# A change to a kernel

A Trainium2 kernel in raw Bass. Each change is traced through the code before it is run; then its result is given, and at the end why.

## The inputs

From the reference program:

~~~python
D_MODEL = 1024
BATCH = 1
SEQ = 512
DEPTH = 2
N_MIXERS = 2
N_GLA_LAYERS = (DEPTH + 1) // 2
N_SWA_LAYERS = DEPTH // 2
GLA_HEADS = 4
GLA_DK = D_MODEL // 2
GLA_DV = D_MODEL
GLA_HK = GLA_DK // GLA_HEADS
GLA_HV = GLA_DV // GLA_HEADS
GLA_GATE_RANK = 16
GLA_GATE_NORMALIZER = 16.0
GLA_CHUNK = 64
GLA_IN = 2 * GLA_DK + 2 * GLA_DV + GLA_GATE_RANK
SWA_HEAD_DIM = 64
SWA_Q_HEADS = D_MODEL // SWA_HEAD_DIM
SWA_GROUP = 8
SWA_KV_HEADS = SWA_Q_HEADS // SWA_GROUP
SWA_WINDOW = 128
SWA_BLOCK = SWA_WINDOW
SWA_IN = (SWA_Q_HEADS + 2 * SWA_KV_HEADS) * SWA_HEAD_DIM
D_FF = 4 * D_MODEL
NORM_EPS = 1e-6
DEPTH_2 = 1
CONV_CH = D_MODEL
CONV_WIDTH = 31
N_HEADS = 16
HEAD_DIM = 64
ATTN_DIM = N_HEADS * HEAD_DIM
DILATION_GROUPS = ((128, 1), (512, 4), (2048, 16))
ATTN_BLOCK = 128
D_FF_2 = 2816
FFN_CONV_WIDTH = 3
EPS = 1e-6
SPLITS = (2 * CONV_CH, 2 * CONV_CH + ATTN_DIM, 2 * CONV_CH + 2 * ATTN_DIM, 2 * CONV_CH + 3 * ATTN_DIM)
_drawn_inputs = setup_inputs
def setup_inputs(seed=0):
    out = dict(first_inputs(seed))
    for name, value in second_inputs(seed + 1).items():
        if name != "x":
            out[name + "_2"] = value
    return out
def setup_inputs(seed=0):
    import zlib
    import numpy as np
    out = dict(_drawn_inputs(seed))
    spreads = {}
    factors = {'gla_b_gate_up': 8.0,
     'swa_sinks': 7.848,
     'gate_b_2': 8.0,
     'conv_b_2': 8.0,
     'conv_norm_g_2': 3.541,
     'q_norm_g_2': 8.0,
     'k_norm_g_2': 8.0,
     'ffn_conv_b_2': 7.807}
    for name, (base, spread) in spreads.items():
        noise = np.random.default_rng([zlib.crc32(name.encode()), seed]).standard_normal(out[name].shape)
        drawn = base * np.exp(spread * noise) if base else spread * noise
        out[name] = __import__('jax').numpy.asarray(drawn.astype(out[name].dtype))
    for name, factor in factors.items():
        out[name] = (out[name] * factor).astype(out[name].dtype)
    return out
~~~

## The kernel

This version passes the check below. Parts that the changes do not touch are left out, as marked.

~~~python
from contextlib import ExitStack
import numpy as np
import concourse.bass as bass
from concourse import mybir
from concourse.alu_op_type import AluOpType as A
F32 = mybir.dt.float32
F32R = mybir.dt.float32r
AF = mybir.ActivationFunctionType
AX = mybir.AxisListType
T = 512
D = 1024
DC = D // 128
DFF = 4096
FF2 = 2816
FC2 = FF2 // 128
RAW, SPLIT = 3, 4
FULL = slice(0, T)
# ... lines 18 to 24 stand in the diff
class Values:
    pass
def columns(table, sizes):
    at = 0
    for name, n in sizes:
        table[name] = (at, n)
        at += n
    return at
N_CONST = columns(CONST_AT, [
    ("ident", 128), ("ones", 128), ("blk", 128), ("cum", 128), ("glam", 128),
    ("swam", 256), ("dist", 512), ("logc", 512), ("eps", 1)])
N_PAR = columns(PAR_AT, [
    ("ln_mix_pre", 16), ("ln_mix_post", 16), ("ln_mlp_pre", 16), ("ln_mlp_post", 16),
    ("gla_g_norm", 2), ("swa_bq", 8), ("swa_bk", 1), ("swa_bv", 1), ("swa_b_out", 8),
    ("sinks", 16), ("norm1", 8), ("gate_b", 16), ("conv_w", 8 * 31), ("conv_b", 8),
    ("conv_norm", 8), ("qn", 1), ("kn", 1), ("norm2", 8), ("fcw", 44 * 3), ("fcb", 44)])
def constants():
    c = np.zeros((128, N_CONST), np.float32)
    def put(name, a):
        at, n = CONST_AT[name]
        c[:, at:at + n] = a
    p = np.arange(128)
    put("ident", np.eye(128))
    put("ones", 1.0)
    put("blk", p[:, None] // 64 == p[None, :] // 64)
    same = p[:, None] // 64 == p[None, :] // 64
    tri = same & (p[:, None] <= p[None, :])
    put("cum", tri / 16.0)
    put("glam", tri)
    j = np.arange(256)
    put("swam", np.where((j[None, :] > p[:, None]) & (j[None, :] <= p[:, None] + 128), 0.0, NEG))
    d = p[:, None] + 384 - np.arange(512)[None, :]
    put("dist", d)
    n = (d >= 0) * (1.0 * (d <= 128) + (d % 4 == 0) + (d % 16 == 0))
    put("logc", np.where(n > 0, np.log(np.maximum(n, 1.0)), NEG))
    put("eps", 1e-6)
# ... lines 61 to 63 left out
def put(job, eng, sem, fn, *after, by=1):
    waits = [m for m in after if m is not None]
    if eng in LAG and len(job.past[eng]) >= LAG[eng]:
        waits.append(job.past[eng][-LAG[eng]])
    job.count[sem] = job.count.get(sem, 0) + by
    job.todo[eng].append((waits, fn, sem, by))
    job.last[eng] = (sem, job.count[sem])
    job.past[eng].append(job.last[eng])
    return job.last[eng]
def quiet(job, eng, fn, *after):
    job.todo[eng].append(([m for m in after if m is not None], fn, None, 0))
def load(job, sem, out, in_, *after):
    return put(job, SP, sem, lambda e: e.dma_start(out, in_), *after, by=16)
def act(job, sem, out, in_, func, *after, **kw):
    return put(job, ACT, sem, lambda e: e.activation(out, in_, func, **kw), *after)
def tt(job, sem, out, a, b, op, *after):
    return put(job, DVE, sem, lambda e: e.tensor_tensor(out, a, b, op), *after)
def ptt(job, sem, out, a, b, op, *after):
    return put(job, POOL, sem, lambda e: e.tensor_tensor(out, a, b, op), *after)
def stt(job, sem, out, a, s, b, op0, op1, *after):
    return put(job, DVE, sem, lambda e: e.scalar_tensor_tensor(out, a, s, b, op0, op1), *after)
def ts(job, sem, out, a, s, op, *after):
    return put(job, DVE, sem, lambda e: e.tensor_scalar(out, a, s, None, op), *after)
# ... lines 87 to 97 left out
def memory(nc):
# ... lines 99 to 108 left out
    m.WR = place("WR", [128, RAW, 1024])
# ... lines 110 to 112 left out
    m.CONST = place("CONST", [128, N_CONST])
    m.PAR = place("PAR", [128, N_PAR])
# ... lines 115 to 118 left out
    m.DG = place("DG", [128, T])
    m.TMP = place("TMP", [128, 2, T])
    m.SMALL = place("SMALL", [128, 64])
# ... lines 122 to 124 left out
    m.HIDH = arena("HIDH", [128, 16, T], 0, F32R)
# ... lines 126 to 130 left out
    m.V = arena("V", [128, 4, D], 24)
# ... lines 132 to 135 left out
    m.GLR = arena("GLR", [33, T], 70)
# ... lines 137 to 151 left out
    m.AT2 = arena("AT2", [128, 2, T], 66)
    m.OL = arena("OL", [128, 8, T], 0, F32R)
    m.OH = arena("OH", [128, 8, T], 16, F32R)
# ... lines 155 to 159 left out
    m.ps = [nc.alloc_psum_tensor(f"ps{i}", [128, 512], F32) for i in range(8)]
    return m
def cst(m, name):
    at, n = CONST_AT[name]
    return m.CONST[:, at:at + n]
def par(m, name, a=0, n=None):
    at, size = PAR_AT[name]
    return m.PAR[:, at + a:at + a + (size if n is None else n)]
def begin(mem, d, order, until):
    job = Values()
    job.m, job.d, job.until = mem, d, until
    job.todo, job.past = [{e: [] for e in (ACT, DVE, POOL, PE, SP)} for _ in range(2)]
    job.count, job.last = {}, {}
    job.order, job.used, job.items = order, [], 0
    job.raw, job.wlo, job.unit = {}, {}, {}
    job.banks, job.cut_on = [0, 1, 2], DVE
    job.pending, job.taps, job.pace = [], [], 0
    job.clear = {b: None for b in range(8)}
    job.acc_read, job.dg_read, job.dg_made, job.tmp_read = [None] * 2, [None] * 2, [None] * 2, [None] * 2
    job.sq_read = [[None] * 2, [None] * 2]
    job.rs_read = job.rs2_read = None
    job.m_read = [None, None]
    job.hh_read = [None, None]
    job.x, job.h, job.mm = [[[None] * DC, [None] * DC] for _ in range(3)]
    job.acc, job.rs = [None, None], [None, None]
    job.rs_half = None
    return job
def fetch(job):
    u = len(job.raw)
    if job.order is None or u >= len(job.order):
        return
    w = job.order[u]
    job.raw[u] = load(job, f"raw{u % RAW}", job.m.WR[:, u % RAW, 0:w.n * 128], w.ap, job.wlo.get(u - RAW))
def cut(job):
    while job.order is not None:
# ... lines 195 to 198 left out
        raw, hi, lo = job.m.WR[:, u % RAW, 0:n], job.m.WH[:, u % SPLIT, 0:n], job.m.WL[:, u % SPLIT, 0:n]
        whi = act(job, "whi", hi, raw, AF.Copy, job.raw[u], job.unit.get(u - SPLIT))
        if job.cut_on == POOL:
            job.wlo[u] = ptt(job, "wlop", lo, raw, hi.bitcast(F32), A.subtract, whi)
        else:
            job.wlo[u] = tt(job, "wlo", lo, raw, hi.bitcast(F32), A.subtract, whi)
        fetch(job)
# ... lines 206 to 218 left out
def chunk_product(job, w, hi, lo, cols, b, c, *after):
    ps = job.m.ps[b][:, 0:cols.stop - cols.start]
# ... lines 221 to 224 left out
        e.matmul(ps, wh, xh, start=c == 0, stop=False)
        e.matmul(ps, wh, xl, start=False, stop=False)
        return e.matmul(ps, wl, xh, start=False, stop=c == w.n - 1)
    waits = [job.wlo.get(w.u), job.clear[b]] if c == 0 else []
    if c < w.n - 1:
        quiet(job, PE, go, *waits, *after)
        return None
    done = put(job, PE, "unit", go, *waits, *after)
    if cols.stop == T:
        job.unit[w.u] = done
    return done
def queue_product(job, item, evac, b=None):
    w, hi, lo, cols, marks = item
# ... lines 238 to 241 left out
        done = chunk_product(job, w, hi, lo, cols, b, c, *(marks(c) if marks else []))
    job.pending.append((evac, cols, b, done))
def more_taps(job):
    for _ in range(min(job.pace, len(job.taps))):
        job.taps.pop(0)()
def drain(job, keep=0):
    while len(job.pending) > keep:
        evac, cols, b, done = job.pending.pop(0)
        evac(cols, job.m.ps[b][:, 0:cols.stop - cols.start], done)
        job.clear[b] = ("ev", job.count["ev"])
def products(job, items, between=None):
    for i, (item, evac) in enumerate(items):
        queue_product(job, item, evac)
        drain(job, 1)
        more_taps(job)
# ... lines 257 to 259 left out
def on_h(job, w, cols=FULL, wait=False):
# ... lines 261 to 264 left out
def square(job, i, c, src, *after):
    cols = HALF[i]
    if c == 0:
        job.acc[i] = act(job, "sq0", job.m.ACC[:, cols], src, AF.Square, *after, job.acc_read[i])
        return
    s = c % 2
    sq = act(job, "sq", job.m.SQ[:, s, cols], src, AF.Square, *after, job.sq_read[i][s])
    job.acc[i] = ptt(job, "acc", job.m.ACC[:, cols], job.m.ACC[:, cols], job.m.SQ[:, s, cols], A.add, sq, job.acc[i])
    job.sq_read[i][s] = job.acc[i]
def sums(job, i):
    m = job.m
    ps, cols = m.ps[3], HALF[i]
    def count(e):
        for j in range(2):
            t = cols.start + j * 128
            x = e.matmul(ps[:, j:j + 1], m.ACC[:, t:t + 128], cst(m, "ones")[:, 0:1], start=True, stop=True)
        return x
    done = job.acc_read[i] = put(job, PE, "sums", count, job.acc[i], job.clear[3])
    r = m.SMALL[:, 2 * i:2 * i + 2]
    root = job.clear[3] = act(job, "root", r, ps[:, 0:2], AF.Sqrt, done, job.dg_made[i], bias=cst(m, "eps"), scale=1.0 / D)
    inv = put(job, DVE, "inv", lambda e: e.reciprocal(r, r), root)
    for j in range(2):
        t = cols.start + j * 128
        job.dg_made[i] = ts(job, "dg", m.DG[:, t:t + 128], cst(m, "ident"), r[:, j:j + 1], A.mult, inv, job.dg_read[i])
    return job.dg_made[i]
def spread(job, i, out, dg, after):
    m = job.m
    cols = HALF[i]
    ps = m.ps[3][:, cols]
    mm = put(job, PE, "spread", lambda e: e.matmul(ps, cst(m, "ones"), m.DG[:, cols], start=True, stop=True),
             dg, job.clear[3])
    job.dg_read[i] = mm
    job.clear[3] = act(job, "rs", out[:, cols], ps, AF.Copy, mm, after)
    return job.clear[3]
def pre(job, i, g, c):
    m = job.m
    cols, gc = HALF[i], g[:, c:c + 1]
    x = m.X[:, c, cols]
    hi = act(job, "hhi", m.HH[:, c, cols], x, AF.Copy, job.x[i][c], job.hh_read[i], scale=gc)
    job.h[i][c] = stt(job, "hlo", m.HL[:, c, cols], x, gc, m.HH[:, c, cols].bitcast(F32), A.mult, A.subtract,
                         hi, job.x[i][c])
    square(job, i, c, x)
def post(job, i, g, c, rs):
    m = job.m
    cols = HALF[i]
    mc, x = m.M[:, c, cols], m.X[:, c, cols]
    job.rs2_read = stt(job, "post", mc, mc, g[:, c:c + 1], m.RS2[:, cols], A.mult, A.mult, rs, job.mm[i][c])
    if c % 4 == 3:
        job.x[i][c] = job.m_read[1] = tt(job, "xv", x, x, mc, A.add, job.rs2_read)
    else:
        job.x[i][c] = job.m_read[0] = ptt(job, "x", x, x, mc, A.add, job.rs2_read)
def between(job, i, gpost, a, b, rs):
    for c in range(a, b):
        if gpost is not None:
            for k in ([0, 1, 2] if c == 0 else [c + 2]):
                if k < DC:
                    post(job, i, gpost, k, rs)
        pre(job, i, job.gpre, c)
def pre_sums(job, i):
    job.inv = sums(job, i)
def pre_spread(job, i):
    job.rs[i] = spread(job, i, job.m.RS, job.inv, job.rs_read)
def three(job, ws, hi, lo, cols, b, marks, evac, start=0, stop=DC):
# ... lines 328 to 332 left out
def four(job, ws, hi, lo, cols, b, b3, marks, evac, then=None):
# ... lines 334 to 342 left out
def ends(job, ws, hi, lo, marks, evac, gpost, second_half=None):
    drain(job)
    job.cut_on = DVE
# ... lines 346 to 350 left out
    job.items = 0
# ... lines 352 to 356 left out
        job.hh_read[0] = job.pending[-1][3]
    job.rs_half = None
    for j in range(4, 8):
        queue_product(job, (ws[j], hi, lo, HALF[1], None), evac(j))
        drain(job, 1)
        if j == 4 and gpost is not None:
            job.inv2 = sums(job, 0)
# ... lines 364 to 367 left out
def starts(job, ws, evac, gpost, begun):
    hi, lo = job.m.HH, job.m.HL
    rs = job.rs_half
    if job.pending:
        job.hh_read[1] = job.pending[-1][3]
# ... lines 373 to 377 left out
    if gpost is not None:
        job.inv2 = sums(job, 1)
    for c in range(begun, DC):
        between(job, 0, gpost, c, c + 1, rs)
        three(job, ws, hi, lo, HALF[0], 5, half[0], evac, c, c + 1)
    if gpost is not None:
        rs = spread(job, 1, job.m.RS2, job.inv2, job.rs2_read)
    between(job, 1, gpost, 0, 2, rs)
    queue_product(job, on_h(job, ws[3], HALF[0], True), evac(3), 4)
    pre_sums(job, 0)
    for c in range(2, DC):
        between(job, 1, gpost, c, c + 1, rs)
        three(job, ws, hi, lo, HALF[1], 0, half[1], evac, c - 2, c - 1)
        if c == 3:
            pre_spread(job, 0)
    three(job, ws, hi, lo, HALF[1], 0, half[1], evac, 6, 8)
    free_bank(job, 5)
    queue_product(job, on_h(job, ws[3], HALF[1], True), evac(3), 5)
    pre_sums(job, 1)
    drain(job, 4)
    job.items = 0
    queue_product(job, on_h(job, ws[4]), evac(4), 6)
    pre_spread(job, 1)
    drain(job, 1)
def emit(job):
    m, d = job.m, job.d
    load(job, "const", m.CONST[:, :], d["const"])
    const = load(job, "const", m.PAR[:, :], d["par"])
    fetch(job)
    for c in range(DC):
        job.x[0][c] = job.x[1][c] = load(job, f"x{c}", m.X[:, c, :], d["x"][:, c, :])
    job.wgu = load(job, "wgu", m.WGU[:, :], d["wgu"])
    for _ in range(RAW - 1):
        fetch(job)
    ready = put(job, DVE, "pads", lambda e: e.memset(m.GLR[32:33, :], 1.0), const)
    act(job, "b8", m.SMALL[:, 56:64], par(m, "swa_bq"), AF.Copy, const, scale=0.125)
    act(job, "b8", m.SMALL[:, 55:56], par(m, "qn"), AF.Copy, scale=0.125)
    gla_part(job)
    if job.until == ("mix", 0):
        return finish(job)
    mlp_part(job, 0, par(m, "ln_mix_post", 0, 8), par(m, "ln_mlp_post", 0, 8), par(m, "ln_mix_pre", 8, 8))
    swa_part(job, par(m, "ln_mlp_post", 0, 8))
    mlp_part(job, 1, par(m, "ln_mix_post", 8, 8), par(m, "ln_mlp_post", 8, 8), par(m, "norm1"))
    second_part(job, par(m, "ln_mlp_post", 8, 8))
    ffn_part(job)
    finish(job)
def finish(job):
    src = job.m.M if job.until else job.m.X
    marks = job.mm if job.until else job.x
    for c in range(DC):
        done = load(job, "out", job.d["out"][:, c, :], src[:, c, :], marks[0][c], marks[1][c])
    job.todo[SP].append(([done], None, None, 0))
def to_m(job, j, bias=None):
    def evac(cols, ps, done):
        m = job.m
        out = m.M[:, j, cols]
        if bias is None:
            t = put(job, DVE, "ev", lambda e: e.tensor_copy(out, ps), done, *job.m_read)
        else:
            t = ts(job, "ev", out, ps, bias[:, j:j + 1], A.add, done, *job.m_read)
# ... lines 438 to 444 left out
def gla_part(job):
    m = job.m
    ps = m.ps
    w = [weights(job.d["gla_in"][j]) for j in range(25)]
    job.gpre = par(m, "ln_mix_pre", 0, 8)
    kq = {}
    def evac(j):
        def f(cols, p, done):
            rs = job.rs[0 if cols.start == 0 else 1]
            also = job.rs[1] if cols == FULL else None
            if j == 0:
                job.glr = tt(job, "ev", m.GLR[0:32, cols], p[0:32, :], m.RS[0:32, cols], A.mult, done, rs)
            elif j <= 4:
                kq["k", j - 1] = tt(job, "ev", m.KI[:, j - 1, cols], p, m.RS[:, cols], A.mult, done, rs, also)
            else:
                kq["q", j - 5] = stt(job, "ev", m.Q[:, j - 5, cols], p, 128.0 ** -0.5, m.RS[:, cols], A.mult, A.mult,
                                       done, rs, also)
# ... lines 462 to 464 left out
    def gates():
        for t in range(4):
            z[t] = put(job, PE, "z", lambda e, t=t: e.matmul(
                ps[4 + t][:, :], m.GLR[0:33, t * 128:(t + 1) * 128], m.WGU[0:33, :], start=True, stop=True),
                job.glr, job.wgu, job.clear[4 + t])
    def log_gates():
        for t in range(4):
            act(job, "la0", m.LA[:, t, :], ps[4 + t][:, :], AF.Abs, z[t])
        for t in range(4):
            act(job, "la0", m.LA[:, t, :], m.LA[:, t, :], AF.Exp, scale=-1.0)
        for t in range(4):
            ln = act(job, "la0", m.LA[:, t, :], m.LA[:, t, :], AF.Ln, bias=1.0)
            job.la = stt(job, "la", m.LA[:, t, :], ps[4 + t][:, :], 0.0, m.LA[:, t, :], A.min, A.subtract, ln, z[t])
            job.clear[4 + t] = job.la
    products(job, [(on_h(job, w[j]), evac(j)) for j in range(5, 9)],
             {0: [gates], 1: [log_gates]})
    DEC = m.SMALL[:, 16:48].rearrange("p (h n) -> p h n", h=4)
    ke, e3_read = {}, [None]
    bc, e2, e1, e3 = m.SQ[:, 0, :], m.SQ[:, 1, :], m.ACC[:, :], m.DG[:, :]
    bcv, e3v = bc.rearrange("p (n c) -> p n c", n=8), e3.rearrange("p (n c) -> p n c", n=8)
    kend = {}
    def decays(h):
        b = 4 + h % 2
        def cum(e):
            for t in range(4):
                x = e.matmul(ps[b][:, t * 128:(t + 1) * 128], m.LA[:, t, h * 128:(h + 1) * 128], cst(m, "cum"),
                             start=True, stop=True)
            return x
        done = put(job, PE, "cum", cum, job.la, job.clear[b])
        a0 = act(job, "dec", bc, ps[b][:, :], AF.Copy, done, *job.sq_read[0], *job.sq_read[1])
        a1 = act(job, "dec", e1, ps[b][:, :], AF.Exp, *job.acc_read, kq["q", h])
        a2 = act(job, "dec", e2, ps[b][:, :], AF.Exp, scale=-1.0)
        job.clear[b] = a2
        job.dec = act(job, "dec", DEC[:, h, :], bcv[:, :, 63], AF.Exp)
        kq["q", h] = tt(job, "qd", m.Q[:, h, :], m.Q[:, h, :], e1, A.mult, a1)
        job.acc_read = [kq["q", h]] * 2
        d = tt(job, "qd", e3v, bcv[:, :, 63:64].broadcast_to((128, 8, 64)), bcv, A.subtract, a0, *job.dg_read)
        a3 = act(job, "dec", e3, e3, AF.Exp, d)
        job.sq_read = [[d, d], [d, d]]
        kend[h] = tt(job, "qd", e3, e3, m.KI[:, h, :], A.mult, a3)
        kq["k", h] = tt(job, "qd", m.KI[:, h, :], m.KI[:, h, :], e2, A.mult, a2, kend[h])
        job.sq_read = [[kq["k", h]] * 2, [kq["k", h]] * 2]
    def turn_k(h):
        def tr(e):
            for t in range(4):
                x = e.transpose(ps[6][:, t * 128:(t + 1) * 128], e3[:, t * 128:(t + 1) * 128], cst(m, "ident"))
            return x
        done = put(job, PE, "ket", tr, kend[h], job.clear[6])
        job.dg_read = [done, done]
        ke[h] = act(job, "ke", m.KET[:, h, :, :], ps[6][:, :].rearrange("p (t a) -> p t a", t=4), AF.Copy, done)
        job.clear[6] = ke[h]
    v = {}
    def evac_v(j):
        s = j % 2
        def f(cols, p, done):
            v[j] = tt(job, "ev", m.TMP[:, s, :], p, m.RS[:, :], A.mult, done, job.tmp_read[s])
        return f
    def turn_v(j):
        s = j % 2
        def tr(e):
            for t in range(4):
                x = e.transpose(ps[7][:, t * 128:(t + 1) * 128], m.TMP[:, s, t * 128:(t + 1) * 128], cst(m, "ident"))
            return x
        job.tmp_read[s] = put(job, PE, "vt", tr, v[j], job.clear[7])
        v[j] = job.clear[7] = act(job, "v", m.V[:, :, j * 128:(j + 1) * 128],
                                     ps[7][:, :].rearrange("p (t f) -> p t f", t=4), AF.Copy, job.tmp_read[s])
# ... lines 531 to 541 left out
    mask = cst(m, "glam").rearrange("p (h c) -> p h c", h=1).broadcast_to((128, 4, 128))
    at = m.DG[:, :]
    masked = {}
    def evac_g(j):
        s = j % 2
        def f(cols, p, done):
            a = tt(job, "ev", m.TMP[:, s, :], p, m.RS[:, :], A.mult, done, job.tmp_read[s])
            g[j] = job.tmp_read[s] = act(job, "g", m.G[:, j, :], m.TMP[:, s, :], AF.Silu, a)
        return f
    def scores(t):
# ... lines 552 to 556 left out
        done = put(job, PE, "att", att, kq["k", 3], kq["q", 3], job.clear[4])
        masked[t] = job.clear[4] = tt(job,
            "mask", at.rearrange("p (h c) -> p h c", h=4), ps[4][:, :].rearrange("p (h c) -> p h c", h=4), mask,
            A.mult, done, *job.dg_read)
    def intra(t):
# ... lines 562 to 569 left out
        done = put(job, PE, "intra", f, masked[t], v[7], job.clear[5], job.clear[6])
        job.dg_read = [done, done]
    def chunk(n):
        t, half = n // 2, n % 2
        rows = slice(64 * half, 64 * half + 64)
        if n:
# ... lines 576 to 583 left out
            used[n] = put(job, PE, "inter", inter, st[n - 1])
        if n < 7:
            for pair, b in ((0, 7), (1, 4)):
# ... lines 587 to 592 left out
                done = put(job, PE, "ds", ds, ke[3], v[7], job.clear[b])
                for k in range(2):
                    h = 2 * pair + k
                    if n == 0:
                        st[n] = put(job, DVE, "st", lambda e, h=h, b=b, k=k: e.tensor_copy(
                            m.ST[:, h, :], ps[b][:, k * 256:(k + 1) * 256]), done)
                    else:
                        st[n] = stt(job, "st", m.ST[:, h, :], m.ST[:, h, :], DEC[:, h, n:n + 1],
                                      ps[b][:, k * 256:(k + 1) * 256], A.mult, A.add, done, used[n], job.dec)
                job.clear[b] = st[n]
        if half:
            for k in range(2):
                o[t // 2] = job.clear[5 + k] = act(job,
                    "o", m.M[:, 4 * k:4 * k + 4, t * 128:(t + 1) * 128],
                    ps[5 + k][:, :].rearrange("p (f c) -> p f c", f=4), AF.Copy, used[n])
    y = [[None] * 8, [None] * 8]
    def o_norm(i):
        cols = HALF[i]
        sq = m.LA[:, :, :].rearrange("p a (b t) -> p (a b) t", b=2)
        a = {c: act(job, "sq", sq[:, c, :], m.M[:, c, cols], AF.Square, o[i], o_read[0]) for c in range(8)}
        banks = (3, 0 if i else 3)
        def logs(pair):
            b = banks[pair]
            def count(e):
                for h in range(2):
                    for f in range(2):
                        x = e.matmul(ps[b][:, 256 * h:256 * h + 256], cst(m, "ones"), sq[:, 4 * pair + 2 * h + f, :],
                                     start=f == 0, stop=f == 1)
                return x
            done = o_read[0] = put(job, PE, "sums", count, a[4 * pair + 3], job.clear[b])
            job.clear[b] = act(job, "oln", m.SQ[:, pair, :], ps[b][:, :], AF.Ln, done, job.sq_read[0][pair],
                               job.sq_read[1][pair], bias=cst(m, "eps"), scale=1.0 / 256)
        def roots(pair):
            r = act(job, "oex", m.SQ[:, pair, :], m.SQ[:, pair, :], AF.Exp, scale=-0.5)
            for h in range(2):
                for f in range(2):
                    mc = m.M[:, 4 * pair + 2 * h + f, cols]
                    normed[i, 4 * pair + 2 * h + f] = stt(
                        job, "on", mc, mc, par(m, "gla_g_norm", f, 1), m.SQ[:, pair, 256 * h:256 * h + 256], A.mult,
                        A.mult, r)
# ... lines 633 to 637 left out
    def o_cut(i, c):
        mc = m.M[:, c, HALF[i]]
        a = ptt(job, "og", mc, mc, m.G[:, c, HALF[i]], A.mult, g[c], normed[i, c])
        hi = act(job, "hhi", m.HH[:, c, HALF[i]], mc, AF.Copy, a, job.hh_read[i])
        job.h[i][c] = tt(job, "hlo", m.HL[:, c, HALF[i]], mc, m.HH[:, c, HALF[i]].bitcast(F32), A.subtract, hi, a)
# ... lines 643 to 654 left out
    job.rs_read = job.last[DVE]
    job.hh_read = [job.unit[w[24].u]] * 2
# ... lines 657 to 663 left out
        job.m_read = [job.h[1][7], None]
    job.gpre = par(m, "ln_mlp_pre", 0, 8)
    ends(job, wo, m.HH, m.HL, lambda i: (lambda c: [job.h[i][c]]), lambda j: to_m(job, j), par(m, "ln_mix_post", 0, 8), second_half)
def mlp_part(job, layer, gpost, gend, gnext):
    m = job.m
    wu = [weights(job.d[f"up{layer}"][j]) for j in range(32)]
    wd = [[weights(job.d[f"down{layer}"][o, j]) for j in range(8)] for o in range(4)]
    hid = [[None] * 32, [None] * 32]
    rt_read, down = [None, None], [None] * 4
    def evac_up(i):
        s, r = i % 16, i % 2
# ... lines 675 to 682 stand in the diff
                if HALF[k].start < cols.stop and cols.start < HALF[k].stop:
                    hid[k][i] = lo
        return f
    def up(a, b):
        products(job, [(on_h(job, wu[i]), evac_up(i)) for i in range(a, b)])
    def evac_down(o):
        def of(j):
            def f(cols, p, done):
                out = m.M[:, j, cols]
                if o == 0:
                    t = put(job, DVE, "ev", lambda e: e.tensor_copy(out, p), done, *job.m_read)
# ... lines 694 to 699 left out
    def octet(o):
        s = 8 * (o % 2)
        return (m.HIDH[:, s:s + 8, :], m.HIDL[:, s:s + 8, :], lambda c: [hid[0][8 * o + c], hid[1][8 * o + c]])
    def down_all(o):
        hi, lo, marks = octet(o)
        products(job, [((wd[o][j], hi, lo, FULL, marks if j == 0 else None), evac_down(o)(j)) for j in range(8)])
        down[o] = job.unit[wd[o][7].u]
# ... lines 707 to 713 left out
    job.rs_read = job.last[DVE]
    job.hh_read = [job.unit[wu[31].u]] * 2
    down_all(2)
    job.gpre = gnext
    ends(job, wd[3], *octet(3), evac_down(3), gend)
def swa_part(job, gpost):
    m = job.m
    ps = m.ps
    w = [weights(job.d["swa_in"][j]) for j in range(10)]
    kv, qq, tv = {}, {}, {}
    bq8 = m.SMALL[:, 56:64]
    def evac(j):
        s = j % 2
        def f(cols, p, done):
            tmp = m.TMP[:, s, cols]
            if j != 1:
                a = tt(job, "ev", tmp, p, m.RS[:, cols], A.mult, done, job.rs[0], job.rs[1], job.tmp_read[s])
            if j == 0:
                kv["k"] = job.tmp_read[s] = act(job, "wk", m.WK[:, cols], tmp, AF.Identity, a, bias=par(m, "swa_bk"))
            elif j == 1:
                a = tt(job, "ev", m.WQ[:, 7, cols], p, m.RS[:, cols], A.mult, done, job.rs[0], job.rs[1])
                kv["v"] = act(job, "wv0", m.WQ[:, 7, cols], m.WQ[:, 7, cols], AF.Identity, a, bias=par(m, "swa_bv"))
            else:
                qq[j - 2] = job.tmp_read[s] = act(job, "wq", m.WQ[:, j - 2, cols], tmp, AF.Identity, a,
                                                     kv["turned"] if j == 9 else None, bias=bq8[:, j - 2:j - 1], scale=0.125)
        return f
    starts(job, w, evac, gpost, 4)
    job.cut_on = POOL
    def turn_v(e):
        for t in range(4):
            x = e.transpose(ps[7][:, t * 128:(t + 1) * 128], m.WQ[:, 7, t * 128:(t + 1) * 128], cst(m, "ident"))
        return x
    kv["turned"] = put(job, PE, "wvt", turn_v, kv["v"], job.clear[7])
    kv["v"] = job.clear[7] = act(job, "wv", m.WV[:, :, :], ps[7][:, :].rearrange("p (t f) -> p t f", t=4), AF.Copy,
                                 kv["turned"])
    out = {}
    def done_o(c, p, done, stage):
        if stage == 0:
            out[c] = act(job, "woh", m.WOH[:, c, :], p[:, :], AF.Copy, done)
        else:
            out[c] = tt(job, "wol", m.WOL[:, c, :], p[:, :], m.WOH[:, c, :].bitcast(F32), A.subtract, out[c])
        return out[c]
    score, expo, weigh, turn, out_of, end = attention(
        job, P=m.PW, PT=[m.PTW[:, 0:384], m.PTW[:, 384:896], m.PTW[:, 896:1280], m.PTW[:, 1280:1792]], slots=3,
        q=lambda i, b: m.WQ[64 * (i % 2):64 * (i % 2) + 64, i // 2, b * 128:(b + 1) * 128],
        k=lambda i, k0, n: m.WK[64 * (i % 2):64 * (i % 2) + 64, k0:k0 + n],
        v=lambda i, s: m.WV[:, s, 64 * (i % 2):64 * (i % 2) + 64],
        keys=lambda b: ((b - 1) * 128, 256) if b else (0, 128),
        groups=[[0, 1], [2, 3]], score_banks=[4, 5], turn_banks=[6, 3], out_banks=[7, 2],
        bias=lambda i, b: cst(m, "swam")[:, 0 if b else 128:256],
        have=lambda i: [qq[i // 2], kv["k"]], have_bias=lambda i: None, have_v=lambda i: kv["v"],
        sink=lambda i: par(m, "sinks", 8 * (i % 2) + i // 2, 1), done=done_o)
    def step(i):
        if 0 <= i - 4 < 16:
            end(i - 4, 0)
        if 0 <= i - 2 < 16:
            weigh(i - 2)
        if i < 16:
            score(i)
        if 0 <= i - 4 < 16:
            end(i - 4, 1)
        if 0 <= i - 2 < 16:
            turn(i - 2)
        if i < 16:
            expo(i)
# ... lines 779 to 781 left out
    job.banks = [0, 1]
# ... lines 783 to 787 left out
    job.banks = [0, 1, 2]
    job.rs_read = job.last[DVE]
    job.hh_read = [job.unit[w[9].u]] * 2
    wo = [weights(job.d["swa_out"][j]) for j in range(8)]
    bo = par(m, "swa_b_out")
    job.gpre = par(m, "ln_mlp_pre", 8, 8)
    ends(job, wo, m.WOH, m.WOL, lambda c: [out[c]], lambda j: to_m(job, j, bo), par(m, "ln_mix_post", 8, 8))
def second_part(job, gpost):
    m = job.m
    ps = m.ps
    w = [weights(job.d["in2"][j]) for j in range(56)]
    pad = put(job, DVE, "pads", lambda e: e.memset(m.AP[:, :, 0:30], 0.0), job.unit[job.used[-1].u])
    conv = [pad] * 8
    have_a = {}
    def tap(c, k):
        def go():
            src, wk = m.AP[:, c, k:k + T], par(m, "conv_w", c * 31 + k, 1)
            if k == 0:
                conv[c] = act(job, "tap0", m.M[:, c, :], src, AF.Identity, have_a[c], *m_read, scale=wk,
                                bias=par(m, "conv_b", c, 1))
            else:
                conv[c] = stt(job, "tap", m.M[:, c, :], src, wk, m.M[:, c, :], A.mult, A.add, conv[c], have_a[c])
        return go
    def tap_squares(c):
        def go():
            for i in range(2):
                square(job, i, c, m.M[:, c, HALF[i]], conv[c])
        return go
    def evac_glu(j):
        c, g = j // 2, j % 2
        def f(cols, p, done):
            a = tt(job, "ev", m.AT2[:, g, cols], p, m.RS[:, cols], A.mult, done, job.rs[0], job.rs[1], at2[g])
            if not g:
                have_a["v", c] = put(job, POOL, "av", lambda e: e.tensor_copy(
                    m.AP[:, c, 30 + cols.start:30 + cols.stop], m.AT2[:, 0, cols]), a, pad)
                at2[0] = have_a["v", c]
                return
            b = act(job, "sig", m.AT2[:, 1, cols], m.AT2[:, 1, cols], AF.Sigmoid, a)
            av = m.AP[:, c, 30 + cols.start:30 + cols.stop]
            have_a[c] = at2[1] = ptt(job, "a", av, av, m.AT2[:, 1, cols], A.mult, b)
            if cols.stop == T:
                if c % 2:
                    for k in range(31):
                        job.taps += [tap(c - 1, k), tap(c, k)]
                        if k == 5 and c > 1:
                            job.taps += [tap_squares(c - 3), tap_squares(c - 2)]
                if c == 7:
                    job.taps += [tap_squares(6), tap_squares(7)]
        return f
    at2 = [None, None]
    glu = [w[8 * (j % 2) + j // 2] for j in range(16)]
    starts(job, glu, evac_glu, gpost, 4)
    job.cut_on = POOL
    m_read = list(job.m_read)
    job.pace = 4
    products(job, [(on_h(job, glu[j]), evac_glu(j)) for j in range(5, 16)])
# ... lines 844 to 846 left out
    def evac_qk(c, j):
        i = c % 2
        def f(cols, p, done):
            dst = (m.Q2, m.K2)[j][:, i, :]
            qk[c, j] = tt(job, "ev", dst, p, m.RS[:, :], A.mult, done, qk_read.get(c - 2))
            qk["sq", j] = act(job, "qksq", m.AT2[:, j, :], dst, AF.Square, qk[c, j], at2[j])
        return f
    def norm_qk(c):
        for j, b in ((0, 3), (1, 6)):
            sq = m.AT2[:, j, :]
            t = put(job, PE, "blk", lambda e, sq=sq, b=b: e.matmul(ps[b][:, :], cst(m, "blk"), sq, start=True, stop=True),
                    qk["sq", j], job.clear[b])
            job.clear[b] = act(job, "qkln", sq, ps[b][:, :], AF.Ln, t, bias=cst(m, "eps"), scale=1.0 / 64)
        for j in range(2):
            dst, sq = (m.Q2, m.K2)[j][:, c % 2, :], m.AT2[:, j, :]
            t = act(job, "qkex", sq, sq, AF.Exp, scale=-0.5)
            g = m.SMALL[:, 55:56] if j == 0 else par(m, "kn")
            qk[c, j] = at2[j] = stt(job, "qk", dst, dst, g, sq, A.mult, A.mult, t)
    def evac_v(c):
        def f(cols, p, done):
            v0[c] = tt(job, "ev", m.TMP[:, 0, :], p, m.RS[:, :], A.mult, done, job.tmp_read[0])
        return f
    def turn_v(c):
        def tr(e):
            for t in range(4):
                x = e.transpose(ps[6][:, t * 128:(t + 1) * 128], m.TMP[:, 0, t * 128:(t + 1) * 128], cst(m, "ident"))
            return x
        job.tmp_read[0] = put(job, PE, "v2t", tr, v0[c], job.clear[6])
        v[c] = job.clear[6] = act(job, "v2", m.V2[:, c % 3, :, :], ps[6][:, :].rearrange("p (t f) -> p t f", t=4),
                                     AF.Copy, job.tmp_read[0], v_read.get(c - 3))
    def done_o(c, p, done, stage):
        o[c] = act(job, "o2", m.O[:, c, :], p[:, :], AF.Copy, done)
        return o[c]
    score_head, expo, weigh, turn, put_out, end = attention(
        job, P=m.P, PT=[m.PT[:, r, :] for r in range(4)], slots=2,
# ... lines 882 to 885 left out
        out_banks=[7], bias=lambda i, b: m.BI[:, 512 - 128 * (b + 1):512],
        have=lambda i: [qk[i // 2, 0], qk[i // 2, 1]], have_bias=lambda i: bi[i], have_v=lambda i: v[i // 2], sink=None, done=done_o)
    def score(i):
        bi[i] = stt(job, "bi", m.BI[:, :], cst(m, "dist"), -sl[i], cst(m, "logc"), A.mult, A.add)
# ... lines 890 to 895 left out
    def evac_gate(j):
        s, b = 1, j % 8
        out = (m.GA, m.GB)[j // 8][:, b, :]
        def f(cols, p, done):
            a = tt(job, "ev", m.TMP[:, s, :], p, m.RS[:, :], A.mult, done, job.tmp_read[s])
            gate[j] = job.tmp_read[s] = act(job, "gate", out, m.TMP[:, s, :], AF.Sigmoid, a, v_read[7],
                                               bias=par(m, "gate_b", j, 1))
        return f
    drain(job)
    job.banks = [0, 1]
    job.pace = 5
    def heads(i):
        if i >= 1:
            weigh(i - 1)
        score(i)
        expo(i)
        out(i - 2)
        if i >= 1:
            turn(i - 1)
        more_taps(job)
    for c in range(8):
        queue_product(job, on_h(job, w[16 + c]), evac_qk(c, 0))
        drain(job, 1)
        if c:
            turn_v(c - 1)
            heads(2 * c - 2)
        queue_product(job, on_h(job, w[24 + c]), evac_qk(c, 1))
        drain(job, 1)
        if c:
            heads(2 * c - 1)
        queue_product(job, on_h(job, w[32 + c]), evac_v(c))
        drain(job, 1)
        norm_qk(c)
        more_taps(job)
    queue_product(job, on_h(job, w[40]), evac_gate(0))
    drain(job, 1)
    turn_v(7)
    heads(14)
    queue_product(job, on_h(job, w[41]), evac_gate(1))
    heads(15)
    weigh(15)
    out(14)
    turn(15)
    out(15)
    job.banks = [0, 1, 2]
    job.items = 2
    job.pace = 6
# ... lines 943 to 945 left out
    oh, ch, y = {}, {}, {}
    for c in range(8):
        hi = act(job, "hhi", m.HH[:, c, :], m.O[:, c, :], AF.Copy, o[c], hh_read)
        oh[c] = tt(job, "hlo", m.HL[:, c, :], m.O[:, c, :], m.HH[:, c, :].bitcast(F32), A.subtract, hi, o[c])
# ... lines 950 to 952 left out
    def evac_b(j):
        def f(cols, p, done):
            gb[j] = tt(job, "ev", m.GB[:, j, :], p, m.GB[:, j, :], A.mult, done, gate[8 + j])
        return f
    rs = {}
    def conv_sums(i):
        rs["inv", i] = sums(job, i)
    def conv_spread(i):
        rs[i] = spread(job, i, m.RS2, rs["inv", i], job.rs2_read)
    def conv_out(c):
        if c < 8:
            s = c % 2
# ... lines 965 to 972 stand in the diff
                                             m.OH[:, c - 1, :].bitcast(F32), A.subtract, rs["hi", c - 1])
    def all_taps():
        job.pace = 0
        while job.taps:
            job.taps.pop(0)()
    job.items = 0
    four(job, wa, m.HH, m.HL, FULL, 0, 4, lambda c: [oh[c]], evac_b)
    all_taps()
    drain(job, 1)
    conv_sums(0)
    conv_sums(1)
    products(job, [((wa[j], m.HH, m.HL, FULL, None), evac_b(j)) for j in range(4, 8)],
             {0: [lambda: conv_spread(0), lambda: conv_spread(1)],
              **{1 + k: [lambda k=k: [conv_out(c) for c in range(3 * k, 3 * k + 3)]] for k in range(3)}})
    drain(job)
    job.rs2_read = ch[7]
    hh_read = job.unit[wa[7].u]
    def evac_y(j):
        s = j % 2
        def f(cols, p, done):
            tmp = m.TMP[:, s, :]
            a = tt(job, "ev", tmp, p, m.GA[:, j, :], A.mult, done, gate[j], job.tmp_read[s])
            a = tt(job, "y", tmp, tmp, m.GB[:, j, :], A.add, a)
            hi = act(job, "hhi", m.HH[:, j, :], tmp, AF.Copy, a, hh_read)
            y[j] = job.tmp_read[s] = tt(job, "hlo", m.HL[:, j, :], tmp, m.HH[:, j, :].bitcast(F32), A.subtract, hi)
        return f
    four(job, wc, m.OH, m.OL, FULL, 0, 4, lambda c: [ch[c]], evac_y)
    job.items = 0
    drain(job, 1)
    products(job, [((wc[j], m.OH, m.OL, FULL, None), evac_y(j)) for j in range(4, 8)])
    drain(job)
    job.rs_read = job.last[DVE]
    wo = [weights(job.d["out2"][j]) for j in range(8)]
    job.gpre = par(m, "norm2")
# ... lines 1007 to 1015 left out
def ffn_part(job):
# ... lines 1017 to 1020 left out
    pad = put(job, DVE, "pads", lambda e: e.memset(m.UP[:, :, 0:2], 0.0))
    hid = [[None] * FC2, [None] * FC2]
    down = [None] * 3
    val = {}
    def evac_up(u):
        i, g = u // 2, u % 2
        ch, slot = i + FC2 * g, 2 * (i % 2) + g
        tap = lambda k: par(m, "fcw", ch * 3 + k, 1)
        def f(cols, p, done):
            a, b = cols.start, cols.stop
            buf = m.UP[:, slot, :]
            tmp = m.VAL[:, i % 2, cols] if g == 0 else m.TMP[:, i % 2, cols]
            t = tt(job, "ev", buf[:, 2 + a:2 + b], p, m.RS[:, cols], A.mult, done, job.rs[0], job.rs[1])
            t = act(job, "up", tmp, buf[:, 2 + a:2 + b], AF.Identity, t, pad, job.tmp_read[i % 2],
                      scale=tap(2), bias=par(m, "fcb", ch, 1))
            for k in (1, 0):
                t = stt(job, "uc", tmp, buf[:, k + a:k + b], tap(k), tmp, A.mult, A.add, t)
# ... lines 1038 to 1040 left out
            t = act(job, "silu", tmp, tmp, AF.Silu, t)
            t = tt(job, "uc", tmp, tmp, m.VAL[:, i % 2, cols], A.mult, t)
            hi = act(job, "hidh", m.HIDH[:, s, cols], tmp, AF.Copy, t, down[i // 8 - 2] if i >= 16 else None)
            lo = tt(job, "hidl", m.HIDL[:, s, cols], tmp, m.HIDH[:, s, cols].bitcast(F32), A.subtract, hi)
# ... lines 1045 to 1050 left out
        products(job, [(on_h(job, wu[u]), evac_up(u)) for u in range(a, b)])
    def down_all(o):
# ... lines 1053 to 1055 left out
        products(job, [((wd[o][j], m.HIDH[:, s:s + n, :], m.HIDL[:, s:s + n, :], FULL, marks if j == 0 else None),
                   to_x(job, j)) for j in range(8)])
        down[o] = job.unit[wd[o][7].u]
    starts(job, wu, evac_up, None, 4)
    job.cut_on = POOL
# ... lines 1061 to 1066 left out
def attention(job, P, PT, slots, q, k, v, keys, groups, score_banks, turn_banks, out_banks, bias, have, have_bias, have_v, sink, done):
    m = job.m
    span, place, size = {}, {}, 0
    for blk in range(4):
        span[blk] = keys(blk)
        place[blk] = size
        size += span[blk][1]
    peak, summed, ready, turned, pt_done, pt_read, out_done = {}, {}, {}, {}, {}, {}, {}
    widths = [sum(span[blk][1] for blk in group) for group in groups]
    many = len(groups)
    dg = m.DG[:, :].rearrange("p (b t) -> p b t", b=4)
    def score(i):
        s = i % slots
        st = m.STAT[:, i % 4, :]
        for g, group in enumerate(groups):
            ps = m.ps[score_banks[g]]
            def go(e, group=group, ps=ps):
                at = 0
                for blk in group:
                    k0, n = span[blk]
                    x = e.matmul(ps[:, at:at + n], q(i, blk), k(i, k0, n), start=True, stop=True)
                    at += n
                return x
            last = put(job, PE, "score", go, *(have(i) if g == 0 else []), job.clear[score_banks[g]])
            at = 0
            for blk in group:
                n = span[blk][1]
                p = P[:, s, place[blk]:place[blk] + n]
                d = put(job, DVE, "smax", lambda e, at=at, n=n, blk=blk, ps=ps, p=p: e.tensor_tensor_reduce(
                    out=p, in0=ps[:, at:at + n], in1=bias(i, blk), scale=1.0, scalar=NEG, op0=A.add, op1=A.max,
                    accum_out=st[:, blk:blk + 1]), last, turned.get(i - slots),
                        have_bias(i))
                at += n
            job.clear[score_banks[g]] = d
        nm, sm = st[:, 4:8], st[:, 8:12]
        if sink:
            d = put(job, DVE, "nmax", lambda e: e.tensor_scalar(nm, st[:, 0:4], sink(i), -1.0, A.max, A.mult), d)
        else:
            d = ts(job, "nmax", nm, st[:, 0:4], -1.0, A.mult, d)
        peak[i] = d
        return last
    def expo(i):
        s = i % slots
        st = m.STAT[:, i % 4, :]
        nm, sm = st[:, 4:8], st[:, 8:12]
        for blk in range(4):
            p = P[:, s, place[blk]:place[blk] + span[blk][1]]
            a = act(job, "exp", p, p, AF.Exp, peak[i], bias=nm[:, blk:blk + 1], accum_out=sm[:, blk:blk + 1])
        if sink:
            a = act(job, "exp", st[:, 12:16], nm, AF.Exp, bias=sink(i))
        summed[i] = a
    def weigh(i):
        st = m.STAT[:, i % 4, :]
        sm, inv, a = st[:, 8:12], st[:, 16:20], summed[i]
        if sink:
            a = tt(job, "den", sm, sm, st[:, 12:16], A.add, a)
        d = put(job, DVE, "den", lambda e: e.reciprocal(inv, sm), a)
        ready[i] = ptt(job, "diag", dg, cst(m, "ident").rearrange("p (b t) -> p b t", b=1).broadcast_to((128, 4, 128)),
               inv.rearrange("p (b t) -> p b t", t=1).broadcast_to((128, 4, 128)), A.mult, d, *job.dg_read)
    def turn(i):
        s = i % slots
        for g, group in enumerate(groups):
            b = turn_banks[g]
            def go(e, group=group, b=b):
                at = 0
                for blk in group:
                    for j in range(span[blk][1] // 128):
                        x = e.matmul(m.ps[b][:, at:at + 128],
                                     P[:, s, place[blk] + j * 128:place[blk] + j * 128 + 128], dg[:, blk, :],
# ... lines 1136 to 1138 left out
            turned[i] = put(job, PE, "turn", go, ready[i], job.clear[b])
            r = (many * i + g) % 4
            pt_done[i, g] = job.clear[b] = act(job, "pt", PT[r][:, 0:widths[g]], m.ps[b][:, 0:widths[g]], AF.Copy,
                                               turned[i], pt_read.get(r))
        job.dg_read = [turned[i]] * 2
    def out(i):
        half = 64 * (i % 2)
        b = out_banks[i // 2 % len(out_banks)]
        for g, group in enumerate(groups):
            r = (many * i + g) % 4
            def go(e, group=group, r=r):
                at = 0
                for blk in group:
                    k0, n = span[blk]
                    for j in range(n // 128):
                        x = e.matmul(m.ps[b][half:half + 64, blk * 128:(blk + 1) * 128], v(i, k0 // 128 + j),
# ... lines 1155 to 1157 left out
            pt_read[r] = o = put(job, PE, "pv", go, pt_done[i, g], have_v(i), job.clear[b] if half == 0 else None)
        out_done[i] = o
        return o
    def end(i, stage=0):
        if i % 2:
            b = out_banks[i // 2 % len(out_banks)]
            job.clear[b] = done(i // 2, m.ps[b], out_done[i], stage)
    return score, expo, weigh, turn, out, end
def program(nc, d, until=None):
# ... lines 1167 to 1169 left out
    job = begin(mem, d, [weights(w.ap, w.n) for w in found.used], until)
    emit(job)
    with ExitStack() as ctx:
        sems = {s: ctx.enter_context(nc.semaphore(f"s_{s}")) for s in job.count}
        block = ctx.enter_context(nc.Block())
        @block.sync
        def _(e):
            play(job, SP, e, sems)
        @block.tensor
        def _(e):
            play(job, PE, e, sems)
        @block.scalar
        def _(e):
            play(job, ACT, e, sems)
        @block.vector
        def _(e):
            play(job, DVE, e, sems)
        @block.gpsimd
        def _(e):
            play(job, POOL, e, sems)
# ... lines 1190 to 1199 left out
def layout(i):
    a = {k: np.asarray(v) for k, v in i.items()}
    L = {"const": constants()}
    L["x"] = np.ascontiguousarray(a["x"][0].T.reshape(DC, 128, T).transpose(1, 0, 2))
    wi = a["gla_w_in"][0]
    wi = np.concatenate([wi[:, 3072:3088], np.zeros((D, 112), wi.dtype), wi[:, 512:1024], wi[:, 0:512],
# ... lines 1206 to 1212 left out
    for l in range(2):
        L[f"up{l}"] = tiles(a["mlp_w_up"][l])[:, 0]
        L[f"down{l}"] = np.ascontiguousarray(tiles(a["mlp_w_down"][l]).transpose(1, 0, 2, 3))
# ... lines 1216 to 1225 left out
    par = np.zeros((128, N_PAR), np.float32)
    def put(name, v):
        at, n = PAR_AT[name]
        par[:, at:at + n] = v
# ... lines 1230 to 1262 left out
~~~

## The check

Each version is built for the chip and then run in the instruction-level simulator with its race detector on. The run must end, and the outputs must be finite and agree with the reference within bounds. A version can fail by a data race, a semaphore race, a deadlock, NaN or inf, wrong values, a read of memory that it has not written, or a refusal by the build. The simulator fills memory that was never written with NaN and refuses most reads of bytes that still belong to an earlier tile. The race detector takes semaphore waits and drains, with what follows from them, as order. Queue order serves between TensorE's matmuls and transposes, except in the row-tile case below; on another engine it does not order a compute instruction's write after an earlier compute instruction's read, whatever the distance. It also counts as data races, when nothing orders them, two engines on one PSUM bank and 32-partition quadrant, reads included; two matmuls from different row tiles of one tiling mode into one bank and quadrant; and two Pool instructions in which different Q7 cores both read or both write the same 16 partitions, the cores being counted from each operand's start partition. A wait on an engine's compute instruction covers its earlier compute instructions. Most reads of SBUF or PSUM bytes last written under another tensor's name are refused, padding included.

## Change 1, to the kernel above

~~~diff
--- before.py
+++ after.py
@@ -18,7 +18,7 @@
 HALF = (slice(0, T // 2), slice(T // 2, T))
 ACT, DVE, POOL, PE, SP = "act", "dve", "pool", "pe", "sp"
 NEG = -1.0e30
-LAG = {ACT: 1, DVE: 2, POOL: 1}
+LAG = {ACT: 2, DVE: 2, POOL: 2}
 KB = 1024
 CONST_AT = {}
 PAR_AT = {}
@@ -675,8 +675,8 @@
         def f(cols, p, done):
             buf = m.RT[:, r, cols]
             a = stt(job, "ev", buf, p, 0.0, m.RS[:, cols], A.max, A.mult, done, job.rs[0], job.rs[1], rt_read[r])
-            act(job, "sqr", buf, buf, AF.Square, a)
-            hi = act(job, "hidh", m.HIDH[:, s, cols], buf, AF.Copy, down[i // 8 - 2] if i >= 16 else None)
+            a = act(job, "sqr", buf, buf, AF.Square, a)
+            hi = act(job, "hidh", m.HIDH[:, s, cols], buf, AF.Copy, a, down[i // 8 - 2] if i >= 16 else None)
             lo = tt(job, "hidl", m.HIDL[:, s, cols], buf, m.HIDH[:, s, cols].bitcast(F32), A.subtract, hi)
             rt_read[r] = lo
             for k in range(2):
@@ -965,8 +965,8 @@
             tmp = m.TMP[:, s, :]
             a = stt(job, "cn", tmp, m.M[:, c, :], par(m, "conv_norm", c, 1), m.RS2[:, :], A.mult, A.mult, rs[0], rs[1],
                     job.tmp_read[s])
-            act(job, "silu", tmp, tmp, AF.Silu, a)
-            rs["hi", c] = act(job, "oh", m.OH[:, c, :], tmp, AF.Copy, conv[7])
+            a = act(job, "silu", tmp, tmp, AF.Silu, a)
+            rs["hi", c] = act(job, "oh", m.OH[:, c, :], tmp, AF.Copy, a, conv[7])
         if c:
             s = (c - 1) % 2
             ch[c - 1] = job.tmp_read[s] = tt(job, "ol", m.OL[:, c - 1, :], m.TMP[:, s, :],
~~~

### Trace

1. Hunks in order.
   - `LAG` goes from ACT 1, POOL 1 to ACT 2, POOL 2. It touches every instruction issued through `put` on those queues, and no buffers or shapes.
   - `evac_up` in `mlp_part`: the "sqr" mark is kept and given to "hidh" (buffers RT, HIDH).
   - `conv_out`: the "silu" mark is kept and given to "oh" (buffers TMP, OH).

2. What `LAG` does. `waits.append(job.past[eng][-LAG[eng]])` made every ACT and POOL instruction wait for the one just before it. At 2 it waits for the one before that, which covers all earlier ones. So each neighbouring pair on ACT or POOL that shares bytes, with a write among them, now needs its own mark. Queue order does not serve outside TensorE under the check. The Trainium skill's Bass-independent pages agree in spirit: the DVE page says the DRAIN does not make a same-engine read-after-write safe.

3. Hunk 2. "sqr" writes `buf`, and "hidh" reads it as the next ACT instruction. Its waits now hold `a`, the sqr mark. "hidl" waits `hi`, which is later than sqr. Closed.

4. Hunk 3. "silu" writes `tmp`, and "oh" now waits `a` and `conv[7]`. "ol" waits `rs["hi", c - 1]`. Closed.

5. Other ACT neighbours.
   - `log_gates`: Abs, Exp and Ln on one `t` lie four apart. Closed by lag 2.
   - `decays`: a0 writes bc, then a1, a2, then "dec" reads bc. At "dec" past[-2] is a1, which covers a0. The next head's a0 overwrites bc after "dec" and a3, so past[-2] is at least "dec". Closed.
   - `norm_qk`: the order is qkln0, qkln1, qkex0, qkex1. qkex0 waits qkln0 and qkex1 waits qkln1. Closed.
   - `expo`: the four "exp" take distinct P columns and distinct `sm` columns. The sink "exp" reads `nm`, which DVE made, and `peak[i]` is waited on earlier. Closed.
   - `o_norm`: "oex" reads what "oln" wrote. The order of `logs` and `roots` stands in left-out lines 633 to 637, so this stays open.

6. POOL neighbours.
   - "acc" reads and writes ACC and carries `job.acc[i]` explicitly. Closed.
   - "x" updates take separate chunks `c`.
   - "wlop" waits `whi`, which waits `job.unit.get(u - SPLIT)`. Closed.
   - "diag" waits `*job.dg_read`, and the PE turn behind it waited for the previous diag. Closed.
   - "og" handles separate chunks.

7. POOL in `evac_glu`. For even j, "av" is a `tensor_copy` on POOL that writes `m.AP[:, c, 30 + cols.start:30 + cols.stop]`. For odd j, `ptt(job, "a", av, av, m.AT2[:, 1, cols], A.mult, b)` reads and rewrites the same bytes on POOL. Its only explicit mark is `b`, the sigmoid. Does something order "av" before "a"?
   - `b` waits the odd ev. That ev waits `done`, `job.rs[0]`, `job.rs[1]` and `at2[1]`.
   - `at2[1]` is None or an earlier "a"; "av" goes into `at2[0]`, which only the next even ev reads.
   - The lag waits of ACT and DVE point at their own earlier work. The nearest DVE one is the even ev or other DVE work, none of which waits for "av". So no chain passes through "av".

8. Does another POOL instruction stand between them, so that past[-2] is "av"?
   - In the later `products` for j = 5 to 15, `job.cut_on = POOL` and a cut for a following weight can fall between two evacuations, which may give the order "av", "wlop", "a". That would be covered, though the cut lines are partly left out.
   - In `starts`, `ends` has set `job.cut_on = DVE`. Its tail queues item 4 with `queue_product(job, on_h(job, ws[4]), evac(4), 6)`, runs `pre_spread` (PE and ACT only), then `drain(job, 1)`.
   - Eight half-products are queued in all: items 0, 1, 2, 3 for each half. `drain(job, 4)` leaves at most the second half's four, item 4 makes five, and `drain(job, 1)` pops items 0, 1, 2, 3 of HALF[1] one after another.
   - `drain` itself emits nothing on POOL beyond `evac`, and `more_taps` is not called there.

9. By hand for that drain. POOL gets av(c=0), a(c=0), av(c=1), a(c=1), all on columns 256 to 511. At a(c=0), past[-1] is av(c=0) and past[-2] is an older instruction. At a(c=1), past[-2] is a(c=0). Neither waits for its "av". This is a read after write and a write after write on AP, across all 128 partitions, unordered. Before the change past[-1] supplied the wait. The Trainium skill's GPSIMD page says completion does not hold back the next Pool instruction; the same cores own these partitions here, but the check counts only waits and drains as order.

10. Weighing. Lag 2 adds no wait that could form a cycle: every mark still points backwards. The instructions and spaces are unchanged, so build and memory rules are not touched. The two repaired ACT pairs hold, but the POOL pair "av" then "a" was left relying on lag 1, and the printed tail of `starts` makes it adjacent on every schedule. The unseen `o_norm` order is only a possible second fault. The forecast is a data race on AP in `second_part`.

Verdict before the run: it fails with a data race (chance of passing: 6 in 100).

### Result

The version failed with a data race.

~~~text
RaceCondition: Single-core race (core 0)
READ(AP_85) without proper synchronization with prior op WRITE(AP_85) which is Pool instruction #217, but this READ is only synchronized with Pool instructions through #216.
Prior Instruction I-25013 :  PL TensorCopy wait:S[s_acc]>=125 out=[dt.float32@AP_85_set+30:[[4336, 128], [1, 256]]] in=[dt.float32@AT2_92_set:[[1024, 128], [1, 256]]]  update:S[s_av]++1
Current Instruction I-25016 :  PL TensorTensor wait:S[s_acc]>=126 out=[dt.float32@AP_85_set+30:[[4336, 128], [1, 256]]] in=[dt.float32@AP_85_set+30:[[4336, 128], [1, 256]], dt.float32@AT2_92_set+512:[[1024, 128], [1, 256]]] op=AluOpType.mult  update:S[s_a]++1
~~~

## Trying a fix

Step 7 found this fault. Prior "av" is Pool #217, while current "a" reads it synchronized only through #216, by `S[s_acc]>=126`. Offset +30 with 256 elements is HALF[0], not step 9's HALF[1]. The repair must give "a" its "av" mark, keeping both lags.

~~~diff
--- before.py
+++ after.py
@@ -825,5 +825,5 @@
             b = act(job, "sig", m.AT2[:, 1, cols], m.AT2[:, 1, cols], AF.Sigmoid, a)
             av = m.AP[:, c, 30 + cols.start:30 + cols.stop]
-            have_a[c] = at2[1] = ptt(job, "a", av, av, m.AT2[:, 1, cols], A.mult, b)
+            have_a[c] = at2[1] = ptt(job, "a", av, av, m.AT2[:, 1, cols], A.mult, b, have_a["v", c])
             if cols.stop == T:
                 if c % 2:
~~~

For each half, `drain` pops the even item before the odd one, so `have_a["v", c]` names the matching "av" when "a" is issued. The wait points backwards and orders both the read and the rewrite, with no new semaphore or buffer. In the printed code, later ACT and POOL neighbours with shared bytes carry marks or lie two apart. The left-out lines of `second_part` and `ffn_part` remain the main risk. Chance of passing: 85 in 100.

The patched version passed the check.

The run confirms that the added mark is enough for the check, not that a chip, on which the patched version was not run, needed it. It cures the fault: "a" now waits for the copy whose bytes it rereads and rewrites. Both lags stay at 2, and only the overlap of that pair is given up. The forecast's "pops the even item before the odd one" rests partly on the left-out body of `three`.

## Why change 1 failed

The deciding rule comes from the check: on Pool, queue order does not order a read after a write. Before the change, `job.past[eng][-LAG[eng]]` at lag 1 named "av" itself and so protected "a". Whether a chip is harmed is unclear: both operands start on the same partition, so each Q7 core rereads its own partitions, while the Trainium skill's GPSIMD page warns of partitions that a different core wrote.

The trace in hindsight. The forecast was right, by the real cause. Steps 7 to 9 decided it: "a" carries only `b` as an explicit mark, and "Neither waits for its "av"".

Step 9 worked the second half by hand; the run met the same pair earlier, in the first half. Step 8's order of pending products, and with it step 10's "on every schedule", rests partly on the left-out body of `three`, but the message bears out that the two Pool instructions can be adjacent.

Step 2's "now needs its own mark" is stricter than the rule if it means a mark of the first instruction itself: an order by way of another engine serves too, as step 6 allows for "diag" through the PE turn. Step 7's "which only the next even ev reads" is too narrow, since "qksq" also takes `at2[j]`, but it is issued after the pair and does not order it.

Step 5 left `o_norm` open on left-out lines. The patched version does not touch `o_norm` and passed, so under the check that was no second fault.

To carry over. When a kernel's automatic wait on the preceding instruction is loosened to the one before it, list each adjacent pair on that queue, if it is not TensorE's, that shares bytes, with a write among them, and require an order on the second that does not rest on the queue, such as an explicit mark, as for "av" then "a" on Pool.
